# A change to a kernel

A Trainium2 kernel in raw Bass. Each change is traced through the code before it is run; then its result is given, and at the end why.

## The inputs

From the reference program:

~~~python
D_MODEL = 1024
BATCH = 1
SEQ = 512
DEPTH = 2
GRID_W = 64
CTX_LEN = 256
N_MIXERS = 2
RMS_EPS = 1e-6
RW_HEAD = 64
RW_WIDTH = D_MODEL
RW_HEADS = RW_WIDTH // RW_HEAD
W_LORA = 64
A_LORA = 64
RW_IN_COLS = 4 * RW_WIDTH + 2 * (W_LORA + A_LORA)
RW_MIX_COLS = 3 * RW_WIDTH + 2 * (W_LORA + A_LORA)
GN_EPS = 64e-5
DA_HEADS = 8
DA_HEAD = 64
DA_VHEAD = 2 * DA_HEAD
DA_QW = DA_HEADS * 2 * DA_HEAD
DA_VW = DA_HEADS * DA_VHEAD
DA_GW = DA_VW
DA_IN_COLS = 2 * DA_QW + DA_VW + DA_GW
SUBLN_EPS = 1e-5
ROPE_THETA = 10000.0
ROPE_FREQS = DA_HEAD // 4
Q_BLOCK = 128
N_A = (DEPTH + 1) // 2
N_B = DEPTH // 2
HEAD_DIM = 64
N_HEADS_MOBA = 6
N_HEADS_DIL = 6
N_HEADS_MEM = 4
D_MOBA = N_HEADS_MOBA * HEAD_DIM
D_DIL = N_HEADS_DIL * HEAD_DIM
D_MEM = N_HEADS_MEM * HEAD_DIM
D_MIX = D_MOBA + D_DIL + D_MEM
D_IN = 4 * D_MOBA + 4 * D_DIL + 2 * D_MEM
N_MEM = 256
MOBA_BLOCK = 256
MOBA_TOPK = 3
MOBA_Q_CHUNK = 32
DIL_PATTERNS = ((128, 1), (512, 4), (2048, 16))
EPS = 1e-6
def setup_inputs(seed=0):
    out = dict(first_inputs(seed))
    for name, value in second_inputs(seed + 1).items():
        if name != "x":
            out[name + "_2"] = value
    return out
def setup_inputs(seed=0):
    import zlib
    import numpy as np
    out = dict(_drawn_inputs(seed))
    spreads = {}
    factors = {'norm_g': 6.221,
     'rw_w2': 8.0,
     'rw_a0': 7.242,
     'rw_a2': 7.408,
     'rw_gn_g': 45.395,
     'rw_gn_b': 42.481,
     'da_qn': 8.0,
     'da_kn': 8.0,
     'da_lam': 8.0,
     'da_subln': 64.0,
     'mem_2': 2.775,
     'norm_g_2': 8.0,
     'mem_norm_g_2': 25.204,
     'qk_g_2': 8.0}
    for name, (base, spread) in spreads.items():
        noise = np.random.default_rng([zlib.crc32(name.encode()), seed]).standard_normal(out[name].shape)
        drawn = base * np.exp(spread * noise) if base else spread * noise
        out[name] = jnp.asarray(drawn.astype(out[name].dtype))
    for name, factor in factors.items():
        out[name] = (out[name] * factor).astype(out[name].dtype)
    return out
~~~

## The kernel

This version passes the check below. Parts that the changes do not touch are left out, as marked.

~~~python
from collections import Counter, namedtuple
from contextlib import ExitStack
import math
import numpy as np
import concourse.bass as bass
from concourse import mybir
ALU = mybir.AluOpType
ACT = mybir.ActivationFunctionType
F32 = mybir.dt.float32
F32R = mybir.dt.float32r
AX = mybir.AxisListType
NCTX, NLAT, NT = 256, 512, 768
SBUF_BASE, SBUF_BYTES = 16512, 212832
# ... lines 14 to 57 left out
        before, upto = (s < q, s <= q) if d == 0 else (s > q, s >= q)
# ... lines 59 to 89 left out
NAMES = (
# ... lines 91 to 100 left out
    "scan_in0 scan_in1 s_zero s_set "
    "pp_mm pp_a pp_v iv_mm0 iv_a0 iv_v0 iv_mm1 iv_a1 iv_v1 ch_mm ch_s ch_o "
# ... lines 103 to 109 stand in the diff
    left = [[0, n, g] for g, n in gens]
    while left:
# ... lines 112 to 120 left out
    for _ in paced(*gens):
        pass
def run(gen):
    for _ in gen:
        pass
def some(gen, n):
    for _ in range(n):
        if next(gen, 1):
            return
        yield
def spans(W):
    return [(0, 256), (256, 768)] if W == 768 else ([(0, 512)] if W == 512 else [(0, 256)])
class Place:
    def __init__(self, nc, ctx, T):
        self.nc, self.ctx, self.T = nc, ctx, T
        self.s = Signals(*[ctx.enter_context(nc.semaphore(n)) for n in NAMES])
        self.at = Counter()
        self.top = 0
        self.psum = ctx.enter_context(nc.psum_tensor("ps", [128, 8, 512], F32))
# ... lines 140 to 142 left out
        self.modc = self.sb(ctx, "modc", [2, 24, 2])
# ... lines 144 to 148 left out
        self.halves = self.con[:, CCOLS["blk"][0]:CCOLS["blk"][0] + 128:64]
        self.eps = {v: self.C("eps", k, 1) for k, v in enumerate((1e-6, 1e-5, 64e-5, 1e-12))}
        self.table = [""]
    def sb(self, c, name, cols, dtype=F32, at=None):
        place = self.top if at is None else at
        end = place + (4 * math.prod(cols) + 31) // 32 * 32
        assert end <= SBUF_BYTES, name
        if at is None:
            c.callback(self.back_to, place)
            self.top = end
        return self.nc.alloc_sbuf_tensor_at(name, [128] + list(cols), dtype, offset=SBUF_BASE + place)
    def back_to(self, place):
        self.top = place
# ... lines 162 to 175 left out
class Weights:
    def __init__(self, K, c, name, plan):
        self.K, self.plan = K, plan
        self.raw = K.sb(c, name, [3, 8, 128])
        self.hi, self.lo = K.sb(c, name + "h", [2, 8, 128], F32R), K.sb(c, name + "l", [2, 8, 128], F32R)
        n = len(plan)
# ... lines 182 to 187 stand in the diff
            p += k
        K.at["prod"] = p
    def prod(self, n, j):
        return self.first[n] + j + 1
    def used(self, n):
        return self.first[n] + self.plan[n][1]
    def load(self, e, n):
# ... lines 195 to 214 stand in the diff
        z = K.psum[:, banks[j], 0:b - a]
        for k in range(8):
            if ready is not None and j == 0:
                ready(k)
            e.matmul(z, wh[:, k, :], hi[:, k, a:b], start=k == 0, stop=False)
            e.matmul(z, wh[:, k, :], lo[:, k, a:b], start=False, stop=False)
            m = e.matmul(z, wl[:, k, :], hi[:, k, a:b], start=False, stop=k == 7)
            if k == 7:
                m.then_inc(K.s.prod, 1)
# ... lines 224 to 229 stand in the diff
def products_pe(K, e, W, x, parts, ready):
    hi, lo = x
    e.wait_ge(K.s.w_lo, W.lo0 + max(n for n, a, b, bank in parts) + 1)
    for k in range(8):
        ready(k)
        for n, a, b, bank in parts:
            z, wh, wl = K.psum[:, bank, 0:b - a], W.hi[:, n % 2], W.lo[:, n % 2]
# ... lines 237 to 248 left out
    def __init__(self, K, name, times, sums=True):
        self.K = K
# ... lines 251 to 260 left out
    def pe(self, e, i, m, lhs, sq):
        e.matmul(m, lhs, sq, start=True, stop=True).then_inc(self.ss, 1)
# ... lines 263 to 268 left out
        e.activation(r, r, ACT.Exp, scale=-0.5).then_inc(self.exp, 1)
# ... lines 270 to 291 left out
    def __init__(self, K, c, name, tag, x, W, streams, A, B, hT, n, own, banks, like=None):
        s = K.s
        self.K, self.x, self.W, self.streams, self.A, self.B, self.hT, self.n, self.own = (
            K, x, W, streams, A, B, hT, n, own)
        self.sq, self.ss, self.mul, self.hi, self.lo_v, self.lo_p = (
            (s.nx_sq, s.nx_ss, s.nx_mul, s.nx_hi, s.nx_lo_v, s.nx_lo_p) if name == "nx" else
            (s.nm_sq, s.nm_ss, s.nm_mul, s.nm_hi, s.nm_lo_v, s.nm_lo_p))
# ... lines 299 to 307 left out
        self.cols, self.banks = spans(W), banks
# ... lines 309 to 390 left out
    def dve_tail(self, e, before=lambda: None):
# ... lines 392 to 416 left out
        self.K, self.layer, self.ring, self.mrow = K, layer, ring, mrow
# ... lines 418 to 439 left out
        K = self.K
# ... lines 441 to 443 left out
    def dve_end(self, e, rows):
        K, AB = self.K, self.K.AB[:, self.layer]
        e.wait_ge(K.s.mod_out, self.out0 + rows)
        e.tensor_scalar(AB, K.modc[:, self.layer, 8:16, :], 1.0, None, ALU.add).then_inc(K.s.mod_out, 1)
        g = K.Q("norm_g", 8 * self.layer, 8).unsqueeze(2).to_broadcast([128, 8, 2])
        e.wait_ge(K.s.mod_out, self.out0 + rows + 1)
        e.tensor_tensor(AB, AB, g, ALU.mult).then_inc(K.s.mod_out, 1)
    def ready(self, e):
        e.wait_ge(self.K.s.mod_out, self.out0 + 8)
# ... lines 453 to 474 left out
        K = self.K
# ... lines 476 to 482 left out
    def scaled(self, e):
        e.wait_ge(self.K.s.mod_out, self.out0 + 6)
# ... lines 485 to 501 left out
        self.K, T = K, K.T
# ... lines 503 to 509 left out
        self.hT = (K.sb(c, "hTh", [8, NT], F32R), K.sb(c, "hTl", [8, NT], F32R))
# ... lines 511 to 513 left out
        self.W = Weights(K, c, "wa", plan)
# ... lines 515 to 525 left out
        self.wp, self.er = K.sb(c, "wp", [2, 780]), K.sb(c, "er", [2, 780])
# ... lines 527 to 534 left out
        K = self.K
        def free(j):
            if 2 * n + j >= 4:
                e.wait_ge(K.s.evac_a, 2 * n + j - 3)
# ... lines 539 to 545 left out
        K, s, i = self.K, self.K.s, m % 2
# ... lines 547 to 569 left out
        K, s, i = self.K, self.K.s, m % 2
# ... lines 571 to 587 left out
    def pe_project(self, e, gp):
        for z in range(4):
            yield from self.pe_product(e, 2 + 4 * gp + z)
# ... lines 591 to 594 left out
        K, s = self.K, self.K.s
# ... lines 596 to 633 left out
        K, s = self.K, self.K.s
# ... lines 635 to 643 left out
        K, s = self.K, self.K.s
        sq = self.sqb[:, 0, :]
# ... lines 646 to 673 left out
        K, s = self.K, self.K.s
# ... lines 675 to 683 left out
        K, s, S9 = self.K, self.K.s, self.s9[gp % 2]
        sq, rr = self.sqb[:, 0, :], self.sqb[:, 1, :]
# ... lines 686 to 727 left out
        K, s, u = self.K, self.K.s, gp % 2
# ... lines 729 to 734 left out
        K, s, u = self.K, self.K.s, gp % 2
        S9, k = self.s9[u], self.kb[u]
        kk, r = S9[:, 7, :], S9[:, 8, :]
        sq, rr, bonus = (self.sqb[:, z, :] for z in range(3))
# ... lines 739 to 797 left out
        K, s = self.K, self.K.s
# ... lines 799 to 822 left out
        K, s, u = self.K, self.K.s, gp % 2
# ... lines 824 to 827 left out
        K, s = self.K, self.K.s
# ... lines 829 to 836 left out
        for _ in range(5):
# ... lines 838 to 847 left out
        for _ in range(5):
# ... lines 849 to 854 left out
        K, s, S9 = self.K, self.K.s, self.s9[1]
        sq, rr = self.sqb[:, 0, :], self.sqb[:, 1, :]
# ... lines 857 to 887 left out
        for _ in range(8):
            yield
    def dve_last(self, e):
        K, s, S9, k = self.K, self.K.s, self.s9[1], self.kb[1]
        kk, r = S9[:, 7, :], S9[:, 8, :]
        sq, rr, bonus = (self.sqb[:, z, :] for z in range(3))
# ... lines 894 to 955 left out
        K, s = self.K, self.K.s
# ... lines 957 to 959 left out
        for _ in range(4):
# ... lines 961 to 966 left out
        for _ in range(8):
# ... lines 968 to 971 left out
    def together(self, project, post, last, fill):
        run(project(0))
        for gp in range(7):
            pace((post(gp), 8), (project(gp + 1), 12))
        run(some(last, 2))
        pace((last, 14), (some(fill, 30), 30))
    def sp(self, e):
        K = self.K
# ... lines 980 to 989 left out
    def pe(self, e, fill):
        K, s = self.K, self.K.s
        e.wait_ge(s.cs_silu, 1)
        e.wait_ge(s.con, 16)
        for i in range(16):
            self.mod.pe_part(e, i)
            if i < 8:
                self.norm.pe_sum(e, i)
            if i % 4 == 0 and i:
                self.mod.pe_turn(e, i // 4 - 1)
        self.mod.pe_turn(e, 3)
        self.pe_first(e)
        for c in (4, 5):
            self.mod.pe_turn(e, c)
        self.together(lambda gp: self.pe_project(e, gp), lambda gp: self.pe_post(e, gp),
                      self.pe_last(e), fill)
    def act(self, e, fill):
        K, s = self.K, self.K.s
# ... lines 1008 to 1033 left out
        K, s = self.K, self.K.s
# ... lines 1035 to 1079 left out
class Scan:
    def __init__(self, K, c, mix):
        self.K = K
# ... lines 1083 to 1085 left out
        K.sb(c, "room", [FRONT - (K.top - K.base) // 4])
        pair = lambda name, cols: [K.sb(c, f"{name}{i}", cols) for i in range(2)]
# ... lines 1088 to 1114 left out
        self.use, self.pp_use, self.ro_use, self.turn_use = [], {}, {}, {}
# ... lines 1116 to 1154 left out
        K, s, w, g, i = self.K, self.K.s, u % 2, u // 6, 6 - 2 * (u % 4)
# ... lines 1156 to 1175 left out
    def free(self, e, i):
        if i:
            e.wait_ge(*self.use[i - 1])
    def pe_prepare(self, e, u):
        K, s, ps, w = self.K, self.K.s, self.K.psum, u % 3
        i = self.pp_use[u]
        A, R = self.arrays(u)
# ... lines 1183 to 1311 left out
        K, ps = self.K, self.K.psum
# ... lines 1313 to 1347 left out
        K, s, ps, w = self.K, self.K.s, self.K.psum, u % 3
# ... lines 1349 to 1422 left out
        banks = ps[:, x:x + 2, :]
# ... lines 1424 to 1460 left out
        banks = ps[:, x:x + 2, :]
# ... lines 1462 to 1504 left out
        for _ in range(16):
# ... lines 1506 to 1552 left out
        lo, hi = sorted(self.tile(u, d) for d in range(2))
# ... lines 1554 to 1565 left out
        for _ in range(2):
# ... lines 1567 to 1570 left out
        K, s = self.K, self.K.s
        o, sq, rr, src, bg = self.buffers(gp)
# ... lines 1573 to 1589 left out
        K, s = self.K, self.K.s
        o, sq, rr, src, bg = self.buffers(gp)
# ... lines 1592 to 1609 left out
        K, s = self.K, self.K.s
        o, sq, rr, src, bg = self.buffers(gp)
# ... lines 1612 to 1627 left out
        K, s = self.K, self.K.s
        o, sq, rr, src, bg = self.buffers(gp)
# ... lines 1630 to 1663 left out
    def fill(self, prepare, first, second):
        yield from prepare(0)
        yield from paced((some(first, 8), 8), (prepare(1), 6))
        yield from paced((some(first, 8), 8), (some(second, 8), 8), (prepare(2), 6))
    def together(self, fill, second, prepare, invert, chain, readout):
        def prepared(u):
            if u < 24:
                yield from prepare(u)
            for gp in self.read_with(u):
                yield from readout(gp)
        inverts = {1: second}
        def inverse(u, n):
            if u not in inverts:
                inverts[u] = invert(u)
            return some(inverts[u], n), n
        run(fill)
        for u in range(24):
            parts = [(chain(u), 3)]
            if u + 1 < 24:
                parts.append(inverse(u + 1, 8))
            if u + 2 < 24:
                parts.append(inverse(u + 2, 8))
            if u + 3 < 24:
                parts.append((prepared(u + 3), 11 if self.read_with(u + 3) else 6))
            pace(*parts)
    def sp(self, e):
        K, s = self.K, self.K.s
# ... lines 1691 to 1707 left out
    def pe(self, e, fill, second):
        self.together(fill, second, lambda u: self.pe_prepare(e, u), lambda u: self.pe_invert(e, u),
                      lambda u: self.pe_chain(e, u), lambda gp: self.pe_readout(e, gp))
# ... lines 1711 to 1723 left out
        self.K, self.W, self.scan, self.mod = K, W, scan, scan.mod
# ... lines 1725 to 1729 left out
        self.hT = None
# ... lines 1731 to 1744 left out
        K, s, scan = self.K, self.K.s, self.scan
# ... lines 1746 to 1762 left out
        K, s = self.K, self.K.s
# ... lines 1764 to 1793 left out
        K, s, rs = self.K, self.K.s, self.scan.rs
# ... lines 1795 to 1803 left out
        for gp, (o, sq, rr, src, bg), bank in self.pairs():
# ... lines 1805 to 1809 left out
        for gp, (o, sq, rr, src, bg), bank in self.pairs():
# ... lines 1811 to 1817 left out
        for gp, (o, sq, rr, src, bg), bank in self.pairs():
# ... lines 1819 to 1829 left out
        K, s, rs = self.K, self.K.s, self.scan.rs
        for gp, (o, sq, rr, src, bg), bank in self.pairs():
# ... lines 1832 to 1838 left out
        for gp, (o, sq, rr, src, bg), bank in self.pairs():
            for j, (a, b) in enumerate(self.cols):
                rs.dve_first(e, 2 * gp + j, K.psum[:, bank + j, 0:b - a], sq[:, a:b], rr[:, a:b], 64e-5, 64.0)
        for gp, (o, sq, rr, src, bg), bank in self.pairs():
# ... lines 1843 to 1869 left out
        K, s, W = self.K, self.K.s, self.W
        (hi, lo), wh, wl = self.yT, W.hi[:, k % 2], W.lo[:, k % 2]
# ... lines 1872 to 1886 left out
    def pe(self, e):
        K, s = self.K, self.K.s
        e.wait_ge(s.ch_o, 24)
        for gp, (o, sq, rr, src, bg), bank in self.pairs():
            for j, (a, b) in enumerate(self.cols):
                m = e.matmul(K.psum[:, bank + j, 0:b - a], K.blk, src[:, a:b], start=True, stop=True)
            m.then_inc(s.ro_mm, 1)
        self.turned_in(e)
        self.pe_part(e, 0, 0, 2)
        for gp, (o, sq, rr, src, bg), bank in self.pairs():
            e.wait_ge(s.ro_sq, gp + 1)
            for j, (a, b) in enumerate(self.cols):
                m = e.matmul(K.psum[:, bank + j, 0:b - a], K.blk, sq[:, a:b], start=True, stop=True)
            m.then_inc(s.ro_mm, 1)
        self.pe_part(e, 0, 2, 6)
        self.pe_part(e, 1, 0, 6)
        for k in range(2):
            self.pe_part(e, k, 6, 8)
        e.wait_ge(s.ra_m, self.scan.rs.done(15))
        for k in range(2, 8):
            self.pe_part(e, k, 0, 8)
            self.norm.pe_sum(e, k - 2)
        self.norm.pe_sum(e, 6)
        self.norm.pe_sum(e, 7)
class Diff:
    def __init__(self, K, c, W, hT, x2, norm):
        self.K, self.W, self.hT, self.x2, self.norm = K, W, hT, x2, norm
# ... lines 1914 to 1917 left out
        self.sq = [K.sb(c, "sqa0", [512]), K.sb(c, "sqa1", [NT]), K.sb(c, "sqa2", [512])]
        self.R = [None, K.sb(c, "Ra1", [NT]), K.sb(c, "Ra2", [512])]
        self.rq, self.mq = two("rqa", [8]), K.sb(c, "mqa", [8])
        self.tm = two("tma", [512])
        self.p = [[K.sb(c, f"p{q}{i}", [NT]) for i in range(3)] for q in range(2)]
# ... lines 1923 to 1928 stand in the diff
            ("nr_sq", 24), ("nr_mul", 8), ("nr_rq", 512), ("nr_rk", 512), ("nr_sin", 16), ("nr_cos", 16), ("nr_sum", 16),
            ("tok_t", 16), ("tok_c", 16), ("sc_mm", 64), ("sm_max", 64), ("sm_neg", 64), ("sm_exp", 64),
            ("sm_df", 128), ("tr_mm", 64), ("tr_a", 32), ("tr_v", 32), ("pv_mm", 8), ("pv_c", 8), ("pv_sq", 8),
            ("pv_n", 8), ("at_y", 8), ("yt_hi", 8), ("yt_lo", 8))}
        self.use = []
# ... lines 1934 to 1944 left out
    def pe_product(self, e, n, W, i):
        ready = (lambda k: None)
        return product_pe(self.K, e, self.W, n, self.hT, self.cols[W], [q % 3 for q in i],
                          lambda j: self.take(e, i[j]), ready)
    def pe_project(self, e, h):
        K, s, psum = self.K, self.K.s, self.K.psum
# ... lines 1951 to 1962 left out
        bank = self.take(e, i + 2)
        for qt in range(4):
# ... lines 1965 to 1994 left out
        K, s, psum = self.K, self.K.s, self.K.psum
        n, i, b = 8 + 4 * h, 11 * h, h % 2
        ev = self.ea0 + 6 * h
# ... lines 1998 to 2042 left out
        K.table[0] = "silu"
# ... lines 2044 to 2054 left out
        K, s, psum = self.K, self.K.s, self.K.psum
# ... lines 2056 to 2058 left out
        def scaled(buf, R, z, count):
            e.wait_ge(s.ra_r, self.ra.done(3 * h + count))
            e.wait_ge(s.nr_sum, 2 * h + z + 1)
            e.tensor_tensor(buf[:, :], buf[:, :], R[:, :], ALU.mult).then_inc(s.nr_mul, 1)
# ... lines 2063 to 2119 left out
    @staticmethod
    def score_banks(h, qt, cc):
        return (4, 6, 0)[(2 * qt + cc) % 3 if h == 7 else cc]
# ... lines 2123 to 2131 stand in the diff
                if h == 7 and 2 * qt + cc == 2:
                    for use in self.use[-3:]:
                        e.wait_ge(*use)
                elif h == 7 and 2 * qt + cc > 2:
                    e.wait_ge(s.sm_exp, 2 * z + cc - 2)
                elif z:
                    e.wait_ge(s.sm_exp, 2 * z - 1 + cc)
# ... lines 2139 to 2153 left out
        def turn(qt, n0, n1):
# ... lines 2155 to 2166 left out
            m.then_inc(s.tr_mm, 1)
        e.wait_ge(s.nr_mul, h + 1)
# ... lines 2169 to 2174 left out
        for qt in range(4):
            if qt:
# ... lines 2177 to 2191 stand in the diff
        e.wait_ge(s.tr_v, 4 * h + 4)
        e.wait_ge(s.tok_c, 2 * h + 2)
        for n in range(6):
            m = e.matmul(psum[:, 3, :], v[:, n, :], self.aT[b][:, n, :], start=n == 0, stop=n == 5)
        m.then_inc(s.pv_mm, 1)
        yield
    def pe_end(self, e, h):
        K, s = self.K, self.K.s
        e.wait_ge(s.pv_sq, h + 1)
        self.rb.pe(e, h, K.psum[:, 3, :], K.ones, self.sq[2][:, :])
    def act_attend(self, e, h):
        K, s, psum, b = self.K, self.K.s, self.K.psum, h % 2
        def scores(qt):
            z = 4 * h + qt
            st = self.st[z % 3]
# ... lines 2207 to 2219 left out
        for qt in range(4):
# ... lines 2221 to 2239 left out
    def dve_attend(self, e, h):
        K, s, psum, b = self.K, self.K.s, self.K.psum, h % 2
        def scores(qt):
            z = 4 * h + qt
            st = self.st[z % 3]
# ... lines 2245 to 2288 left out
    def dve_sums(self, e, h):
        self.rb.dve_first(e, h, self.K.psum[:, 3, :], self.sq[2][:, :], self.R[2][:, :], 1e-5, 128.0)
    def dve_end(self, e, h):
        K, s = self.K, self.K.s
        self.rb.dve_rest(e, h, self.sq[2][:, :], self.R[2][:, :], 128.0)
        e.wait_ge(s.rb_r, self.rb.done(h))
        e.scalar_tensor_tensor(out=self.x2[:, h, :], in0=self.x2[:, h, :], scalar=K.sm[:, 68:69],
                               in1=self.R[2][:, :], op0=ALU.mult, op1=ALU.mult).then_inc(s.pv_n, 1)
# ... lines 2297 to 2303 left out
    def pool_end(self, e, h):
        s = self.K.s
        e.wait_ge(s.pv_n, h + 1)
        e.wait_ge(s.evac_a, self.ea0 + 6 * h + 6)
        e.tensor_tensor(self.x2[:, h, :], self.x2[:, h, :], self.gb[h % 2][:, :], ALU.mult).then_inc(s.at_y, 1)
    def act_split(self, e, h):
        s = self.K.s
# ... lines 2311 to 2327 stand in the diff
        end(7)
        split(7)
    def sp(self, e, mem):
        K, s = self.K, self.K.s
# ... lines 2332 to 2352 stand in the diff
        for i in range(2):
# ... lines 2354 to 2358 left out
            e.reduce_sum(sm[:, 64 + i:65 + i], sm[:, 0:64], AX.X).then_inc(s.lam_v, 1)
# ... lines 2360 to 2365 left out
        e.tensor_scalar(sm[:, 72:84], K.Q("qkg"), 0.125, None, ALU.mult).then_inc(s.lam_v, 1)
# ... lines 2367 to 2377 stand in the diff
        two = lambda name, cols: [K.sb(c, f"{name}{i}", cols) for i in range(2)]
# ... lines 2379 to 2382 left out
        with ExitStack() as cl:
# ... lines 2384 to 2391 left out
            end = K.top
        self.aT = [K.sb(c, f"aTc{i}", [4, 512]) for i in range(3)]
        assert K.top >= end
# ... lines 2395 to 2405 stand in the diff
            ("nr_sq", 32), ("nr_mul", self.scaled(16)), ("nr_rq", 768), ("nr_rk", 768), ("nr_sin", 24), ("nr_cos", 24), ("nr_sum", 24),
            ("tok_t", 16), ("tok_c", 16), ("sc_mm", 128), ("sm_max", 128), ("sm_neg", 128), ("sm_exp", 128),
            ("sm_df", 256), ("tr_mm", 128), ("tr_a", 64), ("tr_v", 64), ("pv_mm", 16), ("at_y", 16), ("yt_hi", 16),
# ... lines 2409 to 2417 left out
    def kind(P):
        return min(P % 8 // 3, 2)
# ... lines 2420 to 2423 left out
    def scaled(P):
        return P + 3 * (P // 8) + min(max(P % 8 - 3, 0), 3)
    def block(self, P):
        return 48 + 40 * (P // 8) + 4 * (P % 8)
# ... lines 2428 to 2435 left out
    def pe_project(self, e, P):
# ... lines 2437 to 2452 left out
        bank = self.take(e, i + 2)
# ... lines 2454 to 2553 left out
        def scaled(buf, z):
            if t:
                v = self.turned(P) + z + 1
                e.wait_ge(s.nr_sin, o["nr_sin"] + v)
                e.wait_ge(s.nr_cos, o["nr_cos"] + v)
                e.tensor_tensor(buf, buf, self.tm[z][:, :], ALU.add).then_inc(s.nr_sum, 1)
            if z == 0 and self.kind(P) != 1:
                return
            if t:
                e.wait_ge(s.nr_sum, o["nr_sum"] + v)
            e.wait_ge(s.ra_r, self.ra.done(2 * P + z))
            e.tensor_tensor(buf, buf, self.R[z][:, 0:buf.shape[-1]], ALU.mult).then_inc(s.nr_mul, 1)
# ... lines 2566 to 2609 left out
    def steps(self, scores, scale, finish):
        scores(0)
        yield
        for z in range(8):
            scale(z)
            if z % 2 == 0 and z < 6:
                scores(z + 2)
            if z:
                finish(z - 1)
            yield
        finish(7)
# ... lines 2621 to 2644 stand in the diff
            e.wait_ge(s.sm_df, o["sm_df"] + 2 * i + 2)
            if i >= 2:
                e.wait_ge(s.tr_a if i % 2 else s.tr_v, o["tr_a" if i % 2 else "tr_v"] + i // 2)
# ... lines 2648 to 2650 left out
            m.then_inc(s.tr_mm, 1)
            if P % 8 == 7 and z % 2 and z > 1:
                last_values(z // 2 - 1)
        def last_values(qt):
            e.wait_ge(s.tr_a, o["tr_a"] + 4 * P + qt + 1)
# ... lines 2656 to 2666 left out
        def values():
# ... lines 2668 to 2670 left out
            e.wait_ge(s.tr_a, o["tr_a"] + 4 * P + 4)
            e.wait_ge(s.tr_v, o["tr_v"] + 4 * P + 4)
            e.wait_ge(s.tok_c, o["tok_c"] + P + 1)
            if P:
                e.wait_ge(s.at_y, o["at_y"] + P)
            nk = 4 if t else 2
            for y in range(nk):
                q0 = 128 * y if t else 0
                for j in range(2):
                    m = e.matmul(psum[64 * j:64 * j + 64, 6, q0:512], v[:, y, 64 * j:64 * j + 64],
                                 self.aT[(2 * P + j) % 3][:, y, q0:512], start=y == 0, stop=y == nk - 1,
# ... lines 2682 to 2688 stand in the diff
        def exponent(z):
            i, n = 8 * P + z, self.keys(P, z)
            st, pp = self.st[i % 4], self.pr[i % 4]
            K.exp_ln(e)
# ... lines 2693 to 2699 stand in the diff
            if j:
                e.wait_ge(s.tr_mm, o["tr_mm"] + i + 1)
                if P:
# ... lines 2703 to 2709 stand in the diff
        e.activation(self.yT[0][:, P % 8, :], self.yo[:, :], ACT.Copy).then_inc(s.yt_hi, 1)
    def dve_attend(self, e, P):
        K, s, psum, o = self.K, self.K.s, self.K.psum, self.c0
        kind = self.kind(P)
        def maximum(z):
            i, qt, n = 8 * P + z, z // 2, self.keys(P, z)
            st, pp = self.st[i % 4], self.pr[i % 4]
            if i >= 4:
                e.wait_ge(s.tr_mm, o["tr_mm"] + i - 3)
            e.wait_ge(s.sc_mm, o["sc_mm"] + i + 1)
            if kind < 2:
                w0 = (1024 if kind == 0 else 1536) + 384 - 128 * qt
                e.tensor_tensor_reduce(out=pp[:, 0:n], in0=psum[:, 4 + i % 2, 0:n], in1=self.bc[:, w0:w0 + n],
# ... lines 2723 to 2729 stand in the diff
            else:
                e.wait_ge(s.ra_r, self.ra.done(2 * P))
                e.tensor_scalar(st[:, 1:2], st[:, 0:1], self.rq[P % 2][:, z:z + 1], -1.0, ALU.mult,
                                ALU.mult).then_inc(s.sm_neg, 1)
        def scale(z):
            i, n = 8 * P + z, self.keys(P, z)
            st, pp = self.st[i % 4], self.pr[i % 4]
            e.wait_ge(s.sm_exp, o["sm_exp"] + i + 1)
            e.reciprocal(st[:, 3:4], st[:, 2:3]).then_inc(s.sm_df, 1)
            e.wait_ge(s.sm_df, o["sm_df"] + 2 * i + 1)
            e.tensor_scalar(pp[:, 0:n], pp[:, 0:n], st[:, 3:4], None, ALU.mult).then_inc(s.sm_df, 1)
        def finish(z):
            i, (qt, j), n = 8 * P + z, divmod(z, 2), self.keys(P, z)
            if j == 0:
                e.wait_ge(s.tr_mm, o["tr_mm"] + i + 1)
                if P >= 2:
                    e.wait_ge(s.pv_mm, o["pv_mm"] + P - 1)
                e.tensor_copy(self.aT[(2 * P + j) % 3][:, 0:n // 128, 128 * qt:128 * qt + 128],
                              psum[:, 3, 0:n].rearrange("p (n c) -> p n c", c=128)).then_inc(s.tr_v, 1)
        yield from self.steps(lambda z: (maximum(z), maximum(z + 1)), scale, finish)
        e.wait_ge(s.pv_mm, o["pv_mm"] + P + 1)
        e.wait_ge(s.evac_a, self.ea0 + 4 * P + 4)
        if P:
            e.wait_ge(s.yt_lo, o["yt_lo"] + P)
# ... lines 2754 to 2760 stand in the diff
                        ALU.subtract).then_inc(s.yt_lo, 1)
    def together(self, l, project, attend):
        run(project(8 * l))
# ... lines 2764 to 2783 stand in the diff
            if l < 1 and k:
                self.nx[l + 1].pe_sum(e, k - 1)
        if l < 1:
            self.nx[l + 1].pe_sum(e, 7)
    def act_out(self, e, l):
        s, ev = self.K.s, self.from_y(l)[2]
        if l < 1:
# ... lines 2791 to 2797 stand in the diff
                if k < 3:
                    for m in range(3 * k, min(3 * k + 3, 8)):
# ... lines 2800 to 2802 left out
                e.wait_ge(s.evac_v, ev + k + 1)
# ... lines 2804 to 2807 left out
    def dve_out(self, e, l):
        K, s = self.K, self.K.s
        if l < 1:
# ... lines 2811 to 2825 stand in the diff
        if l < 1:
            run(self.nx[l + 1].dve_tail(e))
# ... lines 2828 to 2834 stand in the diff
            self.W.split_lo(e, 89 + 40 * l)
            run(self.nx[l + 1].pool_tail(e))
    def normed(self, e, l):
        self.nm[l].finished(e)
# ... lines 2839 to 2848 stand in the diff
                self.sp_turn(e, 8 * l + m // 4, m % 4)
            if n == 82:
                e.wait_ge(s.yt_lo, self.c0["yt_lo"] + 8)
                e.dma_start(self.mem[1][:, :, :], K.T["mem"]).then_inc(s.mem_in, 16)
        for k in range(8):
# ... lines 2854 to 2866 stand in the diff
            self.normed(e, l)
            self.together(l, lambda P: self.act_project(e, P), lambda P: self.act_attend(e, P))
# ... lines 2869 to 2883 left out
def build(nc, T):
    with ExitStack() as ctx:
# ... lines 2886 to 2894 left out
        for l in range(2):
            for pi in range(8):
                kind = min(pi // 3, 2)
# ... lines 2898 to 2905 left out
        x2 = K.sb(ctx, "x2", [8, 512], at=SBUF_BYTES - 16384)
        with ExitStack() as c:
            mid = Mid(K, c, W, scan)
            hT = (K.sb(c, "hT1h", [8, NT], F32R), K.sb(c, "hT1l", [8, NT], F32R))
            mid.norm.hT, low = hT, K.top
        with ExitStack() as c:
            diff = Diff(K, c, W, hT, x2, mid.norm)
            assert K.top <= low - 2 * 24576
        second = Second(K, ctx, W, x2, diff)
        block = ctx.enter_context(nc.Block())
        @block.sync
        def _(e):
# ... lines 2918 to 2925 left out
        def _(e):
            ahead = scan.none_invert(e, 1)
            fill = scan.fill(lambda u: scan.pool_prepare(e, u), scan.none_invert(e, 0), ahead)
# ... lines 2929 to 2934 left out
        def _(e):
            ahead = scan.act_invert(e, 1)
            fill = scan.fill(lambda u: scan.act_prepare(e, u), scan.act_invert(e, 0), ahead)
# ... lines 2938 to 2943 left out
        def _(e):
            ahead = scan.dve_invert(e, 1)
            fill = scan.fill(lambda u: scan.dve_prepare(e, u), scan.dve_invert(e, 0), ahead)
# ... lines 2947 to 2952 left out
        def _(e):
            ahead = scan.pe_invert(e, 1)
            fill = scan.fill(lambda u: scan.pe_prepare(e, u), scan.pe_invert(e, 0), ahead)
# ... lines 2956 to 2963 stand in the diff
    from concourse import mybir as _mybir
    from concourse.bass_utils import run_bass_kernel_spmd as _run
# ... lines 2966 to 3018 left out
    for k, a in arrays.items():
        a = _np.ascontiguousarray(a)
        feed["in_" + k] = a
        T[k] = nc.dram_tensor("in_" + k, a.shape, _mybir.dt.float32, kind="ExternalInput").ap()
    for k, shape in (("str", (8, 6, 128, 9, 128)), ("bg", (8, 128, 2, 768)),
                     ("y", (128, 8, 768))):
        T[k] = nc.dram_tensor("s_" + k + "_dram", shape, _mybir.dt.float32, kind="Internal").ap()
    T["x1"] = nc.dram_tensor("x1s", (128, 8, 768), _mybir.dt.float32, kind="Internal").ap()
    T["out"] = nc.dram_tensor("out_x", (128, 8, 512), _mybir.dt.float32, kind="ExternalOutput").ap()
# ... lines 3028 to 3031 left out
~~~

## The check

Each version is built for the chip and then run in the instruction-level simulator with its race detector on. The run must end, and the outputs must be finite and agree with the reference within bounds. A version can fail by a data race, a semaphore race, a deadlock, NaN or inf, wrong values, a read of memory that it has not written, or a refusal by the build. The simulator fills memory that was never written with NaN and refuses most reads of bytes that still belong to an earlier tile.

## Change 1, to the kernel above

~~~diff
--- before.py
+++ after.py
@@ -103,7 +103,7 @@
     "bg_in0 ro_sq ro_v ro_p y_out0 "
     "y_in0 y_in1 y_in2 y_in3 y_hi y_lo y_lo_v ro_mm ro_c ro_b bg_in1 x_in x1_out lam_v lam_e "
     "nr_sq nr_mul nr_rq nr_rk nr_sin nr_cos nr_sum tok_t tok_c "
-    "sc_mm sm_max sm_neg sm_exp sm_df tr_mm tr_a tr_v pv_mm pv_c pv_sq pv_n at_y yt_hi yt_lo x1_in mem_in out"
+    "sc_mm sm_max sm_neg sm_exp sm_df tr_mm tr_a tr_v pv_mm pv_c pv_sq pv_n at_y yt_hi yt_lo x1_in0 x1_in1 mem_in out"
 ).split()
 Signals = namedtuple("Signals", NAMES)
 def paced(*gens):
@@ -182,6 +182,7 @@
         self.sem = [K.s.w_raw0, K.s.w_raw1, K.s.w_raw2]
         self.raw0 = [K.count(f"w_raw{i}", 16 * len(range(i, n, 3))) for i in range(3)]
         self.hi0, self.lo0 = K.count("w_hi", n), K.count("w_lo", n)
+        self.homes = {}
         p, self.first = K.at["prod"], []
         for _, k in plan:
             self.first.append(p)
@@ -195,20 +196,23 @@
         if n >= 3:
             e.wait_ge(self.K.s.w_lo, self.lo0 + n - 2)
         e.dma_start(self.raw[:, n % 3, :, :], self.plan[n][0]).then_inc(self.sem[n % 3], 16)
+    def halves(self, n):
+        return self.homes.get(n) or (self.hi[:, n % 2], self.lo[:, n % 2])
     def split_hi(self, e, n):
         if n < len(self.plan):
             e.wait_ge(self.sem[n % 3], self.raw0[n % 3] + 16 * (n // 3 + 1))
-            if n >= 2:
-                e.wait_ge(self.K.s.prod, self.used(n - 2))
-            e.activation(self.hi[:, n % 2], self.raw[:, n % 3], ACT.Copy).then_inc(self.K.s.w_hi, 1)
+            if n >= 2 and n not in self.homes:
+                e.wait_ge(self.K.s.prod, self.used(n - 4 if n - 2 in self.homes else n - 2))
+            e.activation(self.halves(n)[0], self.raw[:, n % 3], ACT.Copy).then_inc(self.K.s.w_hi, 1)
     def split_lo(self, e, n):
         if n < len(self.plan):
             e.wait_ge(self.K.s.w_hi, self.hi0 + n + 1)
-            e.tensor_tensor(self.lo[:, n % 2], self.raw[:, n % 3], self.hi[:, n % 2].bitcast(F32),
+            hi, lo = self.halves(n)
+            e.tensor_tensor(lo, self.raw[:, n % 3], hi.bitcast(F32),
                             ALU.subtract).then_inc(self.K.s.w_lo, 1)
 def product_pe(K, e, W, n, x, cols, banks, free, ready=None):
     hi, lo = x
-    wh, wl = W.hi[:, n % 2], W.lo[:, n % 2]
+    wh, wl = W.halves(n)
     e.wait_ge(K.s.w_lo, W.lo0 + n + 1)
     for j, (a, b) in enumerate(cols):
         free(j)
@@ -224,6 +228,22 @@
             if b - a > 256 and k == 3:
                 yield
         yield
+def product_part(K, e, W, n, x, k, bank):
+    hi, lo = x
+    (wh, wl), z = W.halves(n), K.psum[:, bank, :]
+    e.matmul(z, wh[:, k, :], hi[:, k, 0:512], start=k == 0, stop=False)
+    e.matmul(z, wh[:, k, :], lo[:, k, 0:512], start=False, stop=False)
+    m = e.matmul(z, wl[:, k, :], hi[:, k, 0:512], start=False, stop=k == 7)
+    if k == 7:
+        m.then_inc(K.s.prod, 1)
+def products_ahead(K, e, W, n, x, banks, free, ready):
+    for j, bank in enumerate(banks):
+        e.wait_ge(K.s.w_lo, W.lo0 + n + j + 1)
+        free(j)
+        for k in range(7):
+            ready(k)
+            product_part(K, e, W, n + j, x, k, bank)
+            yield
 def turn_halves(e, out, x, sem):
     for a in range(0, 128, 32):
         e.dma_start(out[a ^ 32:(a ^ 32) + 32, :], x[a:a + 32, :]).then_inc(sem, 16)
@@ -1923,6 +1943,12 @@
         self.st = [K.sb(c, f"st{i}", [8]) for i in range(3)]
         self.aT = two("aT", [6, 512])
         self.end = K.top
+        self.out_banks = (0, 1, 4)
+        tm = self.end - sum((4 * math.prod(v) + 31) // 32 * 32 for v in ([512],) * 2 + ([NT],) * 6 + ([8],) * 3 +
+                            ([6, 512],) * 2)
+        room = [K.sb(c, f"wo{i}", [8, 128], F32R, at=at)[:, :, :] for i, at in
+                enumerate((self.end + 8192, self.end + 12288, self.end + 16384, tm))]
+        W.homes.update({42: room[0:2], 43: room[2:4]})
         self.ra, self.rb = Rstd(K, "ra", 24), Rstd(K, "rb", 8)
         self.ea0, self.ev0 = K.count("evac_a", 48), K.count("evac_v", 8)
         self.c0 = {w: K.count(w, n) for w, n in (
@@ -2123,9 +2149,23 @@
     def scored(self, h, qt, cc):
         a = self.score_banks(h, qt, cc)
         return self.K.psum[:, a:a + 2, :].rearrange("p a n -> p (a n)")[:, 0:768]
-    def pe_attend(self, e, h):
+    def pe_ahead(self, e):
+        s = self.K.s
+        def free(j):
+            if j == 0:
+                for use in self.use[-3:]:
+                    e.wait_ge(*use)
+                e.wait_ge(s.sm_exp, 8 * 7 + 6)
+            elif j == 2:
+                e.wait_ge(s.sm_exp, 8 * 7 + 7)
+        return products_ahead(self.K, e, self.W, 40, self.hT, self.out_banks, free,
+                              lambda k: e.wait_ge(s.yt_lo, k + 1))
+    def pe_attend(self, e, h, ahead):
         K, s, psum, b = self.K, self.K.s, self.K.psum, h % 2
         q, k, v = self.qb[b], self.kb[b], self.vb[b]
+        def fill(n):
+            if h == 7:
+                run(some(ahead, n))
         def scores(qt):
             z = 4 * h + qt
             for cc in range(2):
@@ -2177,15 +2217,21 @@
                 turn(qt - 1, 4, 6)
             if qt < 2:
                 scores(qt + 2)
+            else:
+                fill(2)
             yield
             turn(qt, 0, 4)
             if h == 7 and qt:
                 values(qt - 1)
+            if qt >= 2:
+                fill(3)
             yield
         turn(3, 4, 6)
+        fill(2)
         yield
         if h == 7:
             values(3)
+            fill(2)
             yield
             return
         e.wait_ge(s.tr_a, 4 * h + 4)
@@ -2311,17 +2357,23 @@
         e.wait_ge(s.prod, self.W.used(39))
         e.wait_ge(s.at_y, h + 1)
         e.activation(self.hT[0][:, h, 0:512], self.x2[:, h, :], ACT.Copy).then_inc(s.yt_hi, 1)
+    def act_ahead(self, e, n):
+        if n == 43:
+            e.wait_ge(self.K.s.nr_mul, 8)
+        self.W.split_hi(e, n)
     def pool_split(self, e, h):
         s = self.K.s
         e.wait_ge(s.yt_hi, h + 1)
         e.tensor_tensor(self.hT[1][:, h, 0:512], self.x2[:, h, :], self.hT[0][:, h, 0:512].bitcast(F32),
                         ALU.subtract).then_inc(s.yt_lo, 1)
-    def together(self, project, attend, end, split):
+    def together(self, project, attend, end, split, ahead):
         run(project(0))
         for h in range(7):
             pace((attend(h), 12), (project(h + 1), 11))
         h = 0
         for _ in attend(7):
+            if 0 < h < 4:
+                ahead(40 + h)
             if 0 < h < 8:
                 split(h - 1)
             h += 1
@@ -2332,21 +2384,22 @@
         self.norm.finished(e)
         e.dma_start(self.ac[:, :], K.T["ac"]).then_inc(s.tables, 16)
         e.dma_start(mem[:, :, :], K.T["mem"]).then_inc(s.mem_in, 16)
-        for n in range(11, 43):
+        for n in range(11, 44):
             self.W.load(e, n)
             if 12 <= n < 42 and n % 4 < 2:
                 self.sp_turn(e, n // 4 - 3, n % 4)
     def pe(self, e):
-        K, s = self.K, self.K.s
-        self.together(lambda h: self.pe_project(e, h), lambda h: self.pe_attend(e, h), lambda h: self.pe_end(e, h),
-                      lambda h: None)
+        ahead = self.pe_ahead(e)
+        self.together(lambda h: self.pe_project(e, h), lambda h: self.pe_attend(e, h, ahead),
+                      lambda h: self.pe_end(e, h), lambda h: None, lambda n: None)
+        return ahead
     def act(self, e):
         K, s = self.K, self.K.s
         e.wait_ge(s.lam_v, 4)
         K.exp_ln(e)
         e.activation(K.sm[:, 64:66], K.sm[:, 64:66], ACT.Exp).then_inc(s.lam_e, 1)
         self.together(lambda h: self.act_project(e, h), lambda h: self.act_attend(e, h), lambda h: self.act_end(e, h),
-                      lambda h: self.act_split(e, h))
+                      lambda h: self.act_split(e, h), lambda n: self.act_ahead(e, n))
     def dve(self, e):
         K, s = self.K, self.K.s
         sm, lv = K.sm, K.Q("lam")
@@ -2367,11 +2420,12 @@
         e.wait_ge(s.lam_v, 9)
         e.wait_ge(s.tables, 48)
         self.together(lambda h: self.dve_project(e, h), lambda h: self.dve_attend(e, h),
-                      lambda h: (self.dve_sums(e, h), self.dve_end(e, h)), lambda h: None)
+                      lambda h: (self.dve_sums(e, h), self.dve_end(e, h)), lambda h: None, lambda n: None)
     def pool(self, e):
         e.wait_ge(self.K.s.tables, 48)
         self.together(lambda h: self.pool_project(e, h), lambda h: self.pool_attend(e, h),
-                      lambda h: self.pool_end(e, h), lambda h: self.pool_split(e, h))
+                      lambda h: self.pool_end(e, h), lambda h: self.pool_split(e, h),
+                      lambda n: self.W.split_lo(e, n))
 class Second:
     def __init__(self, K, c, W, x2, diff):
         self.K, self.W, self.x2, self.diff = K, W, x2, diff
@@ -2395,11 +2449,15 @@
         self.yT = half("yT2", 512)
         self.yo, self.vt = K.sb(c, "yo2", [512]), K.sb(c, "vt2", [512])
         self.qb, self.kb, self.vb, self.gb = two("qc", [512]), two("kc", [512]), two("vc", [4, 128]), two("gc", [512])
+        sq = K.top
         self.sq, self.R, self.tm = two("sqc", [512]), two("Rc", [512]), two("tmc", [512])
         self.rq, self.mq = two("rqc", [8]), K.sb(c, "mqc", [8])
         self.pr = [K.sb(c, f"pc{i}", [512]) for i in range(4)]
         self.st = [K.sb(c, f"stc{i}", [8]) for i in range(4)]
+        room = [K.sb(c, f"wp{i}", [8, 128], F32R, at=at)[:, :, :] for i, at in enumerate((sq + 8192, sq, sq + 4096))]
+        room.append(K.sb(c, "wp3", [8, 128], F32R)[:, :, :])
         assert K.top <= SBUF_BYTES - 16384
+        W.homes.update({z: pair for l in range(2) for z, pair in ((82 + 40 * l, room[0:2]), (83 + 40 * l, room[2:4]))})
         self.ra = Rstd(K, "ra", 32)
         self.ea0, self.ev0 = K.count("evac_a", 64), K.count("evac_v", 16)
         self.c0 = {w: K.count(w, n) for w, n in (
@@ -2621,24 +2679,25 @@
         yield
     def keys(self, P, z):
         return 128 * (z // 2 + 1) if self.kind(P) < 2 else 256
-    @staticmethod
-    def score_bank(P, z):
-        return (0 if P % 8 == 7 and z // 2 % 2 else 4) + z % 2
-    def pe_attend(self, e, P):
+    def pe_ahead(self, e, l):
+        y, lo0, _ = self.from_y(l)
+        first = self.use0[8 * l + 7] + 4
+        def free(j):
+            if j == 0:
+                for use in self.use[first:first + 3]:
+                    e.wait_ge(*use)
+        return products_ahead(self.K, e, self.W, 80 + 40 * l, y, (0, 1, 2), free,
+                              lambda k: e.wait_ge(self.K.s.yt_lo, lo0 + k + 1))
+    def pe_attend(self, e, P, ahead):
         K, s, psum, o, b = self.K, self.K.s, self.K.psum, self.c0, P % 2
         q, k, v, t = self.qb[b], self.kb[b], self.vb[b], self.kind(P) < 2
         def scores(z):
             i, qt, n = 8 * P + z, z // 2, self.keys(P, z)
-            if P % 8 == 7 and z == 2:
-                for use in self.use[self.use0[P] + 4:self.use0[P] + 7]:
-                    e.wait_ge(*use)
-            elif P % 8 == 7 and z:
-                e.wait_ge(s.sm_exp, o["sm_exp"] + i - 2)
-            elif i:
+            if i:
                 taken = s.sm_max if self.kind((i - 1) // 8) < 2 else s.sm_exp
                 e.wait_ge(taken, o["sm_exp"] + i)
             for j in range(2):
-                e.matmul(psum[:, self.score_bank(P, z + j), 0:n], q[64 * j:64 * j + 64, 128 * qt:128 * qt + 128],
+                e.matmul(psum[:, 4 + j, 0:n], q[64 * j:64 * j + 64, 128 * qt:128 * qt + 128],
                          k[64 * j:64 * j + 64, 0:n], start=True, stop=True).then_inc(s.sc_mm, 1)
         def finish(z):
             i, n = 8 * P + z, self.keys(P, z)
@@ -2682,7 +2741,10 @@
                                  skip_group_check=True)
             m.then_inc(s.pv_mm, 1)
         e.wait_ge(s.nr_mul, o["nr_mul"] + self.scaled(P + 1))
-        yield from self.steps(scores, lambda z: None, finish)
+        for z, _ in enumerate(self.steps(scores, lambda z: None, finish)):
+            if P % 8 == 7 and z:
+                run(some(ahead, 2))
+            yield
         values()
     def act_attend(self, e, P):
         K, s, psum, o, b = self.K, self.K.s, self.K.psum, self.c0, P % 2
@@ -2693,7 +2755,7 @@
             e.wait_ge(s.sm_neg, o["sm_neg"] + i + 1)
             if i >= 4:
                 e.wait_ge(s.tr_mm, o["tr_mm"] + i - 3)
-            e.activation(pp[:, 0:n], pp[:, 0:n] if self.kind(P) < 2 else psum[:, self.score_bank(P, z), 0:n], ACT.Exp,
+            e.activation(pp[:, 0:n], pp[:, 0:n] if self.kind(P) < 2 else psum[:, 4 + i % 2, 0:n], ACT.Exp,
                          scale=0.125 if self.kind(P) == 1 else self.rq[b][:, z:z + 1], bias=st[:, 1:2], accum_out=st[:, 2:3]).then_inc(s.sm_exp, 1)
         def finish(z):
             i, (qt, j), n = 8 * P + z, divmod(z, 2), self.keys(P, z)
@@ -2703,7 +2765,14 @@
                     e.wait_ge(s.pv_mm, o["pv_mm"] + P)
                 e.activation(self.aT[(2 * P + j) % 3][:, 0:n // 128, 128 * qt:128 * qt + 128],
                              psum[:, 7, 0:n].rearrange("p (n c) -> p n c", c=128), ACT.Copy).then_inc(s.tr_a, 1)
-        yield from self.steps(lambda z: (exponent(z), exponent(z + 1)), lambda z: None, finish)
+        if P % 8 == 7:
+            self.W.split_hi(e, self.block(P) + 5)
+        for z, _ in enumerate(self.steps(lambda z: (exponent(z), exponent(z + 1)), lambda z: None, finish)):
+            if P % 8 == 7 and z in (1, 2):
+                if z == 2:
+                    e.wait_ge(s.nr_mul, o["nr_mul"] + self.scaled(P + 1))
+                self.W.split_hi(e, self.block(P) + 5 + z)
+            yield
         e.wait_ge(s.at_y, o["at_y"] + P + 1)
         if P >= 8:
             e.wait_ge(s.prod, self.W.used(87))
@@ -2723,7 +2792,7 @@
                                        scale=1.0, scalar=-3.0e38, op0=ALU.add, op1=ALU.max,
                                        accum_out=st[:, 0:1]).then_inc(s.sm_max, 1)
             else:
-                e.reduce_max(st[:, 0:1], psum[:, self.score_bank(P, z), 0:n], AX.X).then_inc(s.sm_max, 1)
+                e.reduce_max(st[:, 0:1], psum[:, 4 + i % 2, 0:n], AX.X).then_inc(s.sm_max, 1)
             e.wait_ge(s.sm_max, o["sm_max"] + i + 1)
             if kind == 1:
                 e.tensor_scalar(st[:, 1:2], st[:, 0:1], -0.125, None, ALU.mult).then_inc(s.sm_neg, 1)
@@ -2754,7 +2823,11 @@
         e.tensor_tensor(self.yo[:, :], psum[:, 6, :], self.gb[P % 2][:, :], ALU.mult).then_inc(s.at_y, 1)
     def pool_attend(self, e, P):
         s, o = self.K.s, self.c0
-        for _ in range(10):
+        for z in range(10):
+            if P % 8 == 7 and z < 3:
+                if z == 1:
+                    e.wait_ge(s.nr_mul, o["nr_mul"] + self.scaled(P + 1))
+                self.W.split_lo(e, self.block(P) + 5 + z)
             yield
         e.wait_ge(s.yt_hi, o["yt_hi"] + P + 1)
         e.tensor_tensor(self.yT[1][:, P % 8, :], self.yo[:, :], self.yT[0][:, P % 8, :].bitcast(F32),
@@ -2764,20 +2837,24 @@
         for P in range(8 * l, 8 * l + 7):
             pace((attend(P), 11), (project(P + 1), 9))
         run(attend(8 * l + 7))
+    def out_bank(self, l, k):
+        return (self.diff.out_banks if l < 0 else (0, 1, 2))[k % 3]
     def from_y(self, l):
         if l < 0:
             return self.diff.hT, self.diff.c0["yt_lo"], self.diff.ev0
         return self.yT, self.c0["yt_lo"] + 8 * l, self.ev0 + 8 * l
-    def pe_out(self, e, l):
+    def pe_out(self, e, l, ahead):
         K, s = self.K, self.K.s
         y, lo0, ev = self.from_y(l)
         e.wait_ge(s.tok_c, self.c0["tok_c"] + 8 * l + 8)
+        run(ahead)
+        e.wait_ge(s.yt_lo, lo0 + 8)
         for k in range(8):
-            def free(j):
-                if k >= 2:
-                    e.wait_ge(s.evac_v, ev + k - 1)
-            ready = (lambda q: e.wait_ge(s.yt_lo, lo0 + q + 1)) if k == 0 else None
-            run(product_pe(K, e, self.W, 80 + 40 * l + k, y, [(0, 512)], [k % 2], free, ready))
+            if k < 3:
+                product_part(K, e, self.W, 80 + 40 * l + k, y, 7, self.out_bank(l, k))
+            else:
+                run(product_pe(K, e, self.W, 80 + 40 * l + k, y, [(0, 512)], [self.out_bank(l, k)],
+                               lambda j: e.wait_ge(s.evac_v, ev + k - 2)))
             if l < 1 and k < 3:
                 for m in range(3 * k, min(3 * k + 3, 8)):
                     self.nm[l + 1].pe_sum(e, m)
@@ -2791,7 +2868,8 @@
             nx, nm = self.nx[l + 1], self.nm[l + 1]
             tail = nm.act_tail(e)
         for k in range(8):
-            self.W.split_hi(e, 81 + 40 * l + k)
+            if k >= 3:
+                self.W.split_hi(e, 81 + 40 * l + k)
             if l < 1:
                 if k == 0:
                     e.wait_ge(s.mem_in, 16 * l + 32)
@@ -2811,15 +2889,15 @@
             tail = self.nm[l + 1].dve_tail(e)
         else:
             tail = iter(())
-        if l < 0:
-            e.wait_ge(s.x1_in, 16)
         for k in range(8):
+            if l < 0 and k in (0, 6):
+                e.wait_ge(s.x1_in1 if k else s.x1_in0, 32 if k else 96)
             e.wait_ge(s.prod, self.W.prod(80 + 40 * l + k, 0))
             if l < 0:
-                e.scalar_tensor_tensor(out=self.x2[:, k, :], in0=K.psum[:, k % 2, :], scalar=K.modc[:, 1, 16 + k, 0:1],
+                e.scalar_tensor_tensor(out=self.x2[:, k, :], in0=K.psum[:, self.out_bank(l, k), :], scalar=K.modc[:, 1, 16 + k, 0:1],
                                        in1=self.x2[:, k, :], op0=ALU.mult, op1=ALU.add).then_inc(s.evac_v, 1)
             else:
-                e.tensor_tensor(self.x2[:, k, :], K.psum[:, k % 2, :], self.x2[:, k, :],
+                e.tensor_tensor(self.x2[:, k, :], K.psum[:, self.out_bank(l, k), :], self.x2[:, k, :],
                                 ALU.add).then_inc(s.evac_v, 1)
             if k >= 3:
                 run(some(tail, 2))
@@ -2828,7 +2906,8 @@
     def pool_out(self, e, l):
         tail = self.nm[l + 1].pool_tail(e) if l < 1 else iter(())
         for k in range(8):
-            self.W.split_lo(e, 81 + 40 * l + k)
+            if k >= 3:
+                self.W.split_lo(e, 81 + 40 * l + k)
             if k >= 3:
                 run(some(tail, 1))
         if l < 1:
@@ -2839,10 +2918,12 @@
         self.nx[l].finished(e)
     def sp(self, e):
         K, s = self.K, self.K.s
-        e.wait_ge(s.yt_lo, self.diff.c0["yt_lo"] + 8)
-        e.dma_start(self.x2[:, :, :], K.T["x1"][:, :, 256:768]).then_inc(s.x1_in, 16)
+        for k in range(8):
+            if k in (0, 6):
+                e.wait_ge(s.yt_lo, self.diff.c0["yt_lo"] + (8 if k else 6))
+            e.dma_start(self.x2[:, k, :], K.T["x1"][:, k, 256:768]).then_inc(s.x1_in1 if k >= 6 else s.x1_in0, 16)
         e.dma_start(self.bc[:, :], K.T["bc"]).then_inc(s.tables, 16)
-        for n in range(43, 128):
+        for n in range(44, 128):
             self.W.load(e, n)
             l, m = divmod(n - 52, 40)
             if 0 <= m < 24 and m % 4 < 2:
@@ -2854,13 +2935,14 @@
             e.wait_ge(s.evac_v, self.ev0 + 9 + k)
             e.dma_start(K.T["out"][:, k, :], self.x2[:, k, :]).then_inc(s.out, 16)
         e.wait_ge(s.out, 128)
-    def pe(self, e):
-        self.pe_out(e, -1)
+    def pe(self, e, ahead):
+        self.pe_out(e, -1, ahead)
         e.wait_ge(self.K.s.tables, 64)
         for l in range(2):
             self.nm[l].finished(e)
-            self.together(l, lambda P: self.pe_project(e, P), lambda P: self.pe_attend(e, P))
-            self.pe_out(e, l)
+            ahead = self.pe_ahead(e, l)
+            self.together(l, lambda P: self.pe_project(e, P), lambda P: self.pe_attend(e, P, ahead))
+            self.pe_out(e, l, ahead)
     def act(self, e):
         self.act_out(e, -1)
         for l in range(2):
@@ -2956,8 +3038,7 @@
             mix.pe(e, fill)
             scan.pe(e, fill, ahead)
             mid.pe(e)
-            diff.pe(e)
-            second.pe(e)
+            second.pe(e, diff.pe(e))
 def kernel(**inputs):
     import numpy as _np
     import concourse.bacc as _bacc
~~~

### Trace

1. Hunks in order.
- NAMES: `x1_in` becomes `x1_in0 x1_in1`.
- Weights: `homes`, `halves`. `split_hi` skips the `prod` wait for homed n, and uses `used(n - 4)` where n-2 is homed.
- `product_part` and `products_ahead`: 7 of 8 k-steps for three products.
- Diff init: homes 42 and 43 at `end + 8192`, `+12288`, `+16384` and `tm`; banks (0, 1, 4).
- Diff `pe_ahead`, `pe_attend` with `fill`, `act_ahead`, `together` with `ahead(41..43)`. SP loads `range(11, 44)`.
- Second init: homes 82, 83, 122, 123 over sq, R, tm and a new `wp3`.
- Second `pe_ahead`; score banks fixed at 4 and 5; act and pool split 81..83 inside attend(7).
- `pe_out`, `act_out`, `dve_out`, `pool_out`: first three splits removed, banks rotate over three.
- Second SP: eight x1 DMAs on two semaphores, loads `range(44, 128)`.

2. x1 loads. k = 0..5 increment `x1_in0` by 16 each, giving 96; k = 6, 7 give 32 on `x1_in1`. DVE waits 96 at k = 0 and 32 at k = 6, both full totals, so no partial count passes. `x2[:, 0..5]` is overwritten after `yt_lo` base+6. Pool's split h increments after reading `x2[:, h]` and itself follows `yt_hi`, so both readers are done.

3. Slots in Weights. Does 44 reuse slot 0 safely? 42 is homed, so the wait is `used(40)`, and 40 is the last user of slot 0. 45 waits `used(41)`. 46 has n-2 = 44 unhomed, so it waits `used(44)`. For 84: `used(80)`, for 85: `used(81)`. These agree.

4. Home of 43 lo in Diff. The sizes after `tm` are 2x2048, 6x3072, 3x32 and 2x12288, so `tm` is the start of tma0, and tma0 with tma1 is 4096 bytes, exactly [8,128]. ACT waits `nr_mul` 8 before hi 43, and pool's lo 43 waits `w_hi`. The shown `scaled` waits for `nr_sum` of 2h+z+1 before its `nr_mul`, so the adds that read tm are over. The areas at `end + 8192` to `end + 20480` depend on layout lines left out; no overlap is shown.

5. Diff's banks. For h = 7 the pairs are (4,6,0)[(2qt+cc)%3]. Banks 0-1 are last used by index 5, freed at `sm_exp` 56+6 = 62, which is the wait at j = 0. Bank 4 is last used by index 6, freed at 63, the wait at j = 2. All scores were issued by qt = 1, before the first fill. PE fills are 2+3+2+3+2+2 = 14 of 21; `run(ahead)` does the other 7. The three groups sit in different banks, so no start flag clears another group's bits.
The first group needs `yt_lo` 7 at k = 6, while ACT's split(6) comes at its yield 7 of attend(7). Whether ACT needs PE's later turns to get there lies in lines left out.

6. Diff loads. Split 43 on ACT needs load 43. Diff's SP now loads 43 before Second's `wait_ge(s.yt_lo, ... 6)`. Load 43 itself waits `w_lo` for split 40, so it does not depend on attention's end. This ordering was plainly needed: left in Second's old place, behind the `yt_lo` wait, it would block. The same question must be put for layers 0 and 1.

7. Second's homes as memory. For P = 7, `kind` = 2 and t is false, so tm is not used by P = 7; hi 82 goes there at z = 1 without an `nr_mul` wait. ACT's exponent at P = 7 has already followed DVE's `sm_neg` of P = 7, which comes after DVE's work for P = 5. Lo 82 in sq follows pool's wait for `scaled(8)` = 8+3 = 11, and 3x1 + 3x2 + 2 = 11, so it is the last scaling. Hi 83 in R follows the same wait on ACT at z = 2. Memory appears free.

8. Second's raw loads for 81..83. block(7) = 48+28 = 76, so ACT splits 81 before the steps, 82 at z = 1, 83 at z = 2. `split_hi(83)` executes `e.wait_ge(self.sem[2], raw0[2] + 16 * 28)`. Loads with n%3 = 2 are 2, 5, ..., 83, which is 28 of them, so this wait needs load 83 itself. Can SP issue load 83 by then? SP's unchanged loop runs, after `self.W.load(e, 82)`:
`if n == 82: e.wait_ge(s.yt_lo, self.c0["yt_lo"] + 8)` and then the `mem[1]` DMA. Load 83 is the next trip, behind that wait.

9. Who raises `yt_lo` to c0+8? In layer 0, `from_y(0)` gives lo0 = c0["yt_lo"], and each P adds one, so c0+8 is the increment of P = 7. Pool makes it at the end of `pool_attend(7)`, after `e.wait_ge(s.yt_hi, o["yt_hi"] + 8)`. ACT raises `yt_hi` for P = 7 at the end of `act_attend(7)`, after all steps, so after its z = 2 body with `split_hi(83)`. Thus ACT waits on load 83, SP waits on `yt_lo` of P = 7, pool waits on ACT's `yt_hi`, and ACT cannot reach it.
Pool is blocked too: at z = 2 its `split_lo(83)` waits `w_hi` of 83, before its `yt_lo` increment.

10. Is there an escape? Load 83 is issued only by SP's `range(44, 128)`; Diff's range ends at 43. `homes` removes only the `prod` wait, not the raw wait, which precedes it in `split_hi`. `steps` yields nine times, so z = 2 is always reached. Formerly split 83 stood in `act_out` at k = 2, after the attention, and the SP wait was then harmless. The cycle does not depend on timing.

11. Layer 1. block(15) = 116, splits 121..123. There is no matching SP wait at n = 122 in the printed lines, so only layer 0 has the cycle.

12. Other places. `pe_out` waits `yt_lo` lo0+8 and then finishes k = 7 in banks 0, 1, 2. For k = 3 the free wait is `evac_v` ev+1, matching the evacuation of product 0 in the same bank. `out_bank` agrees between PE and DVE.

13. Weighing. The layout of Diff's areas and the ACT yield order are not visible and remain only possible faults. The cycle SP → `yt_lo` → `yt_hi` → raw load 83 is certain on every schedule once the run reaches P = 7 of layer 0. The forecast is a hang there.

Verdict before the run: it deadlocks (chance of passing: 3 in 100).

### Result

The version deadlocked.

~~~text
DeadlockException: Deadlock detected!
simulate(): machine quiescent with 28 timeline(s) still parked — deadlock:
  core 0 I-1021: parked on SemWait { wait: SyncWait { sync_type: semaphore, id: 251, ant_name: Some("yt_lo"), wait_mode: sem_ge_imm, wait_value: Some(16), wait_reg: None }, receive_overhead_ns: 0 }
  core 0 I-1871: parked on SemWait { wait: SyncWait { sync_type: semaphore, id: 158, ant_name: Some("w_hi"), wait_mode: sem_ge_imm, wait_value: Some(118), wait_reg: None }, receive_overhead_ns: 35 }
  core 0 I-26966: parked on SemWait { wait: SyncWait { sync_type: semaphore, id: 240, ant_name: Some("sm_exp"), wait_mode: sem_ge_imm, wait_value: Some(126), wait_reg: None }, receive_overhead_ns: 29 }
[cut]
~~~

## Trying a fix

Steps 8 and 9 found this. SP is parked on `yt_lo` 16, which is base 8 plus eight; the `w_hi` 118 waiter fits pool's `split_lo(83)`, with 34 earlier splits; PE's `sm_exp` 126 is `scores(6)`. Load 83 must precede SP's `yt_lo` wait.

~~~diff
--- before.py
+++ after.py
@@ -2929,5 +2929,5 @@
             if 0 <= m < 24 and m % 4 < 2:
                 self.sp_turn(e, 8 * l + m // 4, m % 4)
-            if n == 82:
+            if n == 83:
                 e.wait_ge(s.yt_lo, self.c0["yt_lo"] + 8)
                 e.dma_start(self.mem[1][:, :, :], K.T["mem"]).then_inc(s.mem_in, 16)
~~~

Load 83 waits only for split 80, so it is issued before SP waits for P = 7, and ACT's `split_hi(83)` can go on. The guard on `mem[1]` stays whole, and its DMA still precedes load 84. Layer 1 has no such wait. What remains is the layout in lines left out: the norm banks beside bank 2, and `mem[1]` or norm buffers over the new homes, could hide a race. Chance of passing: 84 in 100.

The patched version passed the check.

The run confirms that the hang is gone with load 83 issued before SP's `yt_lo` wait; the patched version was not run on a chip. The patch cures the fault and gives up none of the early splits or the products ahead. The printed lines show no second such wait. The 34 earlier splits are a reading of left-out lines. The feared race on the norm banks or new homes was not reported.

## Why change 1 failed

The code decides this case. A queue issues in program order, so a load that stands behind a semaphore wait must not be needed by the work that raises that semaphore to the awaited count.

Before change 1 this held: split 83 stood in `act_out` at k = 2, after the attention, so SP's wait was already met. A chip would hang too: the hang page of the Trainium skill names an unsatisfiable set of semaphore waits as a cause. Not run on a chip.

The trace in hindsight. The forecast was right, and steps 8 and 9 decided it. Recounted, 28 loads have remainder 2 up to 83, and `block(7)` is 76.

Step 10 is false in "`steps` yields nine times": one yield at the start, eight in the loop and one after `finish(7)` make ten, as Pool's `range(10)` matches. z = 2 is reached either way. Step 12's "banks 0, 1, 2" holds for layers 0 and 1 only: `pe_out` also runs with l = -1, where `out_banks` is (0, 1, 4).

Step 4's areas past `end`, step 5's yield order and step 7's claim on DVE's work rest on left-out lines. The patched version keeps those lines and passed, which settles them for the simulator only.

To carry over. When a weight split moves earlier, into an attention loop, check that the queue issuing its load does not first wait for a semaphore that is raised only after that split.
